# A change to a kernel

A Trainium2 kernel in raw Bass. Each change is traced through the code before it is run; then its result is given, and at the end why.

## The inputs

From the reference program:

~~~python
D_MODEL = 2048
BATCH = 1
SEQ = 1024
DEPTH = 1
CHUNK = 64
N_MEM = 256
EPS = 1e-6
ROPE_THETA = 10000.0
A_HEADS = 16
A_KV_HEADS = 2
A_GROUP = A_HEADS // A_KV_HEADS
A_HEAD_DIM = 64
A_WINDOW = 128
A_WIN_CHUNKS = A_WINDOW // CHUNK
A_WIDTH = A_HEADS * A_HEAD_DIM
B_HEADS = 4
B_NOPE = 128
B_ROPE = 64
B_V = 128
B_Q_RANK = 512
B_KV_RANK = 256
B_WIDTH = B_HEADS * B_V
Q_BLOCK = 128
M_HEADS = 4
M_HEAD_DIM = 128
M_WIDTH = M_HEADS * M_HEAD_DIM
MIX_WIDTH = A_WIDTH + B_WIDTH + M_WIDTH
IN_SPLITS = (A_WIDTH, A_KV_HEADS * A_HEAD_DIM, A_KV_HEADS * A_HEAD_DIM, A_WIDTH,
             B_Q_RANK, B_KV_RANK, B_ROPE, B_WIDTH,
             M_WIDTH, M_WIDTH)
IN_WIDTH = sum(IN_SPLITS)
kernel_name = 'hybrid_swa_mla_memxattn_gated_layer'
_drawn_inputs = setup_inputs
def setup_inputs(seed: int = 0) -> dict:
    key = jax.random.key(seed)
    ks = jax.random.split(key, 24)
    def nrm(k, shape, scale):
        return jax.random.normal(k, shape, dtype=jnp.float32) * scale
    def gain(k, shape):
        return 1.0 + 0.02 * jax.random.normal(k, shape, dtype=jnp.float32)
    x = nrm(ks[0], (BATCH, SEQ, D_MODEL), 1.0)
    mem = nrm(ks[1], (BATCH, N_MEM, D_MODEL), 1.0)
    offset = jax.random.randint(ks[2], (BATCH, 1), 0, 16, dtype=jnp.int32) * CHUNK
    positions = (offset + jnp.arange(SEQ, dtype=jnp.int32)[None, :]).astype(jnp.int32)
    return {
        'x': x,
        'mem': mem,
        'positions': positions,
        'g_in': gain(ks[3], (DEPTH, D_MODEL)),
        'w_in': nrm(ks[4], (DEPTH, D_MODEL, IN_WIDTH), D_MODEL ** -0.5),
        'a_g_q': gain(ks[5], (DEPTH, A_HEAD_DIM)),
        'a_g_k': gain(ks[6], (DEPTH, A_HEAD_DIM)),
        'a_sinks': nrm(ks[7], (DEPTH, A_HEADS), 0.5),
        'b_g_cq': gain(ks[8], (DEPTH, B_Q_RANK)),
        'b_w_q_up': nrm(ks[9], (DEPTH, B_Q_RANK, B_HEADS * (B_NOPE + B_ROPE)), B_Q_RANK ** -0.5),
        'b_g_ckv': gain(ks[10], (DEPTH, B_KV_RANK)),
        'b_w_kv_up': nrm(ks[11], (DEPTH, B_KV_RANK, B_HEADS * (B_NOPE + B_V)), B_KV_RANK ** -0.5),
        'b_g_q_nope': gain(ks[12], (DEPTH, B_NOPE)),
        'b_g_q_rope': gain(ks[13], (DEPTH, B_ROPE)),
        'b_g_k_nope': gain(ks[14], (DEPTH, B_NOPE)),
        'b_g_k_rope': gain(ks[15], (DEPTH, B_ROPE)),
        'm_g_mem': gain(ks[16], (DEPTH, D_MODEL)),
        'm_w_kv': nrm(ks[17], (DEPTH, D_MODEL, 2 * M_WIDTH), D_MODEL ** -0.5),
        'm_g_q': gain(ks[18], (DEPTH, M_HEAD_DIM)),
        'm_g_k': gain(ks[19], (DEPTH, M_HEAD_DIM)),
        'w_o': nrm(ks[20], (DEPTH, MIX_WIDTH, D_MODEL), MIX_WIDTH ** -0.5),
    }
def setup_inputs(seed=0):
    import zlib
    import numpy as np
    out = dict(_drawn_inputs(seed))
    spreads = {}
    factors = {'g_in': 8.0,
     'a_g_q': 8.0,
     'a_g_k': 8.0,
     'a_sinks': 8.0,
     'b_g_cq': 8.0,
     'b_g_ckv': 8.0,
     'b_g_q_nope': 8.0,
     'b_g_q_rope': 8.0,
     'b_g_k_nope': 8.0,
     'b_g_k_rope': 8.0,
     'm_g_mem': 8.0,
     'm_g_q': 8.0,
     'm_g_k': 8.0}
    for name, (base, spread) in spreads.items():
        noise = np.random.default_rng([zlib.crc32(name.encode()), seed]).standard_normal(out[name].shape)
        drawn = base * np.exp(spread * noise) if base else spread * noise
        out[name] = __import__('jax').numpy.asarray(drawn.astype(out[name].dtype))
    for name, factor in factors.items():
        out[name] = (out[name] * factor).astype(out[name].dtype)
    return out
~~~

## The kernel

This version passes the check below. Parts that the changes do not touch are left out, as marked.

~~~python
from contextlib import ExitStack
import concourse.bass as bass
import numpy as np
from concourse import mybir
F32 = mybir.dt.float32
F32R = mybir.dt.float32r
I32 = mybir.dt.int32
ALU = mybir.AluOpType
ACT = mybir.ActivationFunctionType
X = mybir.AxisListType.X
XY = mybir.AxisListType.XY
P = 128
D = 2048
SEQ = 1024
KT = D // P
# ... lines 16 to 39 left out
CPG = KT // 2
G_LAST = G_MEM0 - 1
CH_KR = G_LAST * CPG
CH_MEM = G_MEM0 * CPG + 2
CH_OUT = CH_MEM + 2 * CPG
NCH = CH_OUT + (D // HALF) * CPG
# ... lines 46 to 53 left out
        self.engine, self.sem, self.n = engine, sem, 0
# ... lines 55 to 60 left out
    before = [s.n for s in steps]
# ... lines 62 to 71 left out
def first(group):
    return CPG * group + (2 if group == G_LAST else 0)
def below(c, n):
    return c < n if isinstance(c, int) else True
def layer(nc, io):
    with ExitStack() as ctx:
        def sem(name):
            return ctx.enter_context(nc.semaphore(name))
# ... lines 80 to 120 left out
        T = at("T", [P, 8, HALF], F32, RT)
# ... lines 122 to 160 left out
        uq_hi = up_at("uq_hi", [P, 4, 768], F32R)
        uq_raw_at = R1 + 16384 + 12288
        uq_lo = up_at("uq_lo", [P, 4, 768], F32R)
        ukv_hi = up_at("ukv_hi", [P, 2, 1024], F32R)
        ukv_raw_at = R1 + 16384 + 24576 + 8192
        ukv_lo = up_at("ukv_lo", [P, 2, 1024], F32R)
        uq_raw = at("uq_raw", [P, 4, 768], F32, uq_raw_at)
        ukv_raw = at("ukv_raw", [P, 2, 1024], F32, ukv_raw_at)
# ... lines 169 to 191 left out
        ps = ctx.enter_context(nc.psum_tensor("ps", [P, 8, HALF], F32))
        def scratch(name, shape):
            return nc.dram_tensor(name, shape, F32, kind="Internal").ap()
        kv_s = scratch("kv_s", [SEQ, HALF])
        cq_s = scratch("cq_s", [SEQ, BQR])
        aq_s = scratch("aq_s", [SEQ, 2, HALF])
        mq_s = scratch("mq_s", [SEQ, HALF])
        gate_s = scratch("gate_s", [KT, P, SEQ])
        km_s = scratch("km_s", [NMEM, HALF])
        vm_s = scratch("vm_s", [NMEM, HALF])
        row_s = scratch("row_s", [3, SEQ])
        w_loaded = [sem(f"w_loaded{i}") for i in range(RAW)]
        hi_ready, lo_ready, w_used = sem("hi_ready"), sem("lo_ready"), sem("w_used")
        x0_loaded = [sem(f"x0_loaded{i}") for i in range(2)]
        x_loaded = [sem(f"x_loaded{i}") for i in range(KT // 2)]
        h_hi_ready, h_lo_ready = sem("h_hi_ready"), sem("h_lo_ready")
        sq_ready, sq_used, sum_ready = sem("sq_ready"), sem("sq_used"), sem("sum_ready")
        row_stored, col_loaded, col_ready = sem("row_stored"), sem("col_loaded"), sem("col_ready")
        rs_stored, rs_row_loaded = sem("rs_stored"), sem("rs_row_loaded")
        consts_loaded, pool_consts = sem("consts_loaded"), sem("pool_consts")
        angles_ready, trig_ready = sem("angles_ready"), sem("trig_ready")
        acc_done, acc_free, mem_done, mem_free = sem("acc_done"), sem("acc_free"), sem("mem_done"), sem("mem_free")
        t_square, t_ready = sem("t_square"), sem("t_ready")
        t_stored, ms_ready, rr_ready = sem("t_stored"), sem("ms_ready"), sem("rr_ready")
# ... lines 216 to 222 stand in the diff
        uq_loaded, ukv_loaded, up_hi, up_lo = sem("uq_loaded"), sem("ukv_loaded"), sem("up_hi"), sem("up_lo")
        u_loaded = [sem(f"u_loaded{i}") for i in range(2)]
        u_turned, u_chi, u_clo, u_up_q, u_up, u_sq = (
            sem("u_turned"), sem("u_chi"), sem("u_clo"), sem("u_up_q"), sem("u_up"), sem("u_sq"))
        u_q_out, u_kv_out = sem("u_q_out"), sem("u_kv_out")
        u_ms, u_rr, u_done, u_qn, u_kn, u_qr = (
            sem("u_ms"), sem("u_rr"), sem("u_done"), sem("u_qn"), sem("u_kn"), sem("u_qr"))
        u_qn_kept, u_kn_kept, u_qr_kept, qr_copied = (
            sem("u_qn_kept"), sem("u_kn_kept"), sem("u_qr_kept"), sem("qr_copied"))
        class Attention:
            def __init__(self, b):
                self.q_loaded = [sem(f"{b}_q_loaded{i}") for i in range(2)]
                self.gates_loaded = sem(f"{b}_gates_loaded")
                self.turned, self.qT = sem(f"{b}_turned"), sem(f"{b}_qT")
                self.scored, self.max, self.exp = sem(f"{b}_scored"), sem(f"{b}_max"), sem(f"{b}_exp")
                self.p, self.p_turned, self.pT = sem(f"{b}_p"), sem(f"{b}_p_turned"), sem(f"{b}_pT")
                self.pv, self.gated = sem(f"{b}_pv"), sem(f"{b}_gated")
        A, B, M = Attention("a"), Attention("b"), Attention("m")
        a_v_loaded = [sem(f"a_v_loaded{i}") for i in range(2)]
        kn_loaded, kn_turned, kn_kept = sem("kn_loaded"), sem("kn_turned"), sem("kn_kept")
        km_loaded, vm_loaded, km_turned, km_kept = sem("km_loaded"), sem("vm_loaded"), sem("km_turned"), sem("km_kept")
        res_loaded = [sem(f"res_loaded{i}") for i in range(2)]
        out_stored = sem("out_stored")
        N_CONSTS = 4
# ... lines 247 to 253 stand in the diff
        MEM_BANKS = ((3, 4), (5, 6))
        LAST_BANKS = (2, 3, 4, 5, 6, 7, 0, 1)
        BSTEPS = [(h, t) for h in range(BH) for t in range(TT)]
        def rotary_place(t):
            return (2, slice(0, 256)) if t < TT - 3 else (1, slice(256 * (t % 2), 256 * (t % 2) + 256))
        @block.sync
        def _(sp):
            def load_w(n, slot, first=False):
                if not first:
                    sp.wait_ge(hi_ready, n - (RAW - 1))
                    sp.wait_ge(lo_ready, n - (RAW - 1))
                sp.dma_start(w_raw[:, slot, :], io["w"][n]).then_inc(w_loaded[slot], 16)
            def load_x(k2):
                sp.dma_start(x_raw[:, 2 * k2:2 * k2 + 2, :],
                             io["xT"][2 * k2:2 * k2 + 2].rearrange("k p s -> p k s")).then_inc(x_loaded[k2], 16)
            load_w(0, 0, first=True)
            for k in range(2):
                sp.dma_start(x_raw[:, k, :], io["xT"][k]).then_inc(x0_loaded[k], 16)
            load_w(1, 1, first=True)
            load_x(1)
            load_w(2, 2, first=True)
            for k2 in range(2, KT // 2):
                load_x(k2)
            mid = CH_OUT // RAW * RAW
            with sp.Fori(1, mid // RAW) as i:
                for s in range(RAW):
                    load_w(i * RAW + s, s)
            n = mid
            while n < CH_OUT:
                load_w(n, n % RAW)
                n += 1
            sp.wait_ge(w_used, CH_MEM)
            for t in range(TT):
                if t >= 2:
                    sp.wait_ge(u_turned, t - 1)
                sp.dma_start(u_in[:, t % 2, 0:BQR], cq_s[t * P:(t + 1) * P, :]).then_inc(u_loaded[t % 2], 16)
                sp.dma_start(u_in[:, t % 2, BQR:], kv_s[t * P:(t + 1) * P, 256:]).then_inc(u_loaded[t % 2], 16)
            sp.wait_ge(w_used, CH_OUT)
            sp.wait_ge(t_stored, 16 * NPOST)
            sp.dma_start(a_kn[:], kv_s[:, 0:P].rearrange("(t p) n -> p t n", p=P)).then_inc(kn_loaded, 16)
            sp.dma_start(c_km[:], km_s.rearrange("(t p) n -> p t n", p=P)).then_inc(km_loaded, 16)
            aq = aq_s.rearrange("s a n -> s (a n)")
            def load_q(c, par):
                wait(sp, A.turned, c - 1)
                sp.dma_start(a_q[:, par, :], aq[bass.ds(c * CHUNK, CHUNK), :]).then_inc(A.q_loaded[par], 16)
            def load_v(c, par):
                wait(sp, A.pv, c - 1)
                row = max(c - 1, 0) if isinstance(c, int) else c - 1
                sp.dma_start(a_v[:, par, :], kv_s[bass.ds(row * CHUNK, P), P:2 * P]).then_inc(a_v_loaded[par], 16)
            def load_a(i):
                for par in range(2):
                    c = i * 2 + par
                    load_v(c, par)
                    if below(c + 4, NCHUNK):
                        load_q(c + 4, par)
                if isinstance(i, int) and i == 0:
                    sp.wait_ge(u_done, TT)
                    sp.dma_start(vM[:], vm_s.rearrange("(t p) n -> p t n", p=P)).then_inc(vm_loaded, 16)
                if isinstance(i, int) and i == 0:
                    sp.wait_ge(u_qr_kept, 2 * TT)
                    for o in range(2):
                        sp.dma_start(q_rope[64 - 64 * o:128 - 64 * o, :, o, :], q_rope[64 * o:64 * o + 64, :, o, :]
                                     ).then_inc(qr_copied, 16)
            load_q(0, 0)
            load_q(1, 1)
            load_q(2, 0)
            load_q(3, 1)
            pipelined(sp, NCHUNK // 2, load_a)
            def load_mq(t, par):
                wait(sp, M.turned, t - 1)
                sp.dma_start(c_q[:, par, :], mq_s[bass.ds(t * P, P), :]).then_inc(M.q_loaded[par], 16)
            sp.wait_ge(A.turned, NCHUNK)
            for t in range(6):
                load_mq(t, t % 2)
            sp.wait_ge(B.p_turned, len(BSTEPS))
# ... lines 329 to 336 left out
            with sp.Fori(n // RAW, NCH // RAW) as i:
# ... lines 338 to 342 left out
        def _(pool):
# ... lines 344 to 350 left out
            pool.dma_start(row_gains[:], io["rows"].to_broadcast([P, row_gains.shape[-1]])).then_inc(consts_loaded, 16)
            pool.dma_start(posi[:], io["positions"]).then_inc(consts_loaded, 16)
            for o in range(2):
                pool.dma_start(sinks[64 * o:64 * o + 64, :], io["sinks"][o:o + 1, :].to_broadcast([64, AJ])
# ... lines 355 to 373 left out
                                ALU.pow).then_inc(rr_ready, 1)
                roots[0] += 1
            pool.wait_ge(sq_used, KT)
            rms_col(0, sumsq[:], SEQ, rs_col)
            pool.dma_start(row_s[2].rearrange("(t p) -> p t", p=P), rs_col[:], allow_slow_non_contiguous=True
                           ).then_inc(rs_stored, 16)
            pool.wait_ge(rs_stored, 16)
            pool.dma_start(rs_row[:], row_s[2:3, :].to_broadcast([P, SEQ])).then_inc(rs_row_loaded, 16)
            rows = lambda a: a.rearrange("(t p) n -> p t n", p=P)
            for post in range(NTOK):
                if post in ROOTS:
                    root(ROOTS[post])
                if post < G_GATE0:
                    dst = {G_KV: kv_s, G_CQ: cq_s, G_AQ0: aq_s[:, 0, :], G_AQ1: aq_s[:, 1, :],
                           G_MQ: mq_s}[post]
                    dst, src = rows(dst), T[:]
                else:
                    j = 4 * (post - G_GATE0)
                    dst = gate_s[j:j + 4].rearrange("c p s -> p c s")
                    src = T[:].rearrange("p (c h) n -> p c (h n)", h=2)
                if post == NTOK - 1:
                    pool.wait_ge(w_used, first(G_LAST) + 2)
                    for q in range(4):
                        pool.dma_start(mem_raw[:, 4 * q:4 * q + 4, :], io["memT"][4 * q:4 * q + 4].rearrange("k p s -> p k s")
# ... lines 398 to 421 stand in the diff
                g.tensor_tensor(rr[:, 0:12], ss[:, 0:12], mhalf[:].to_broadcast([P, 12]), ALU.pow).then_inc(u_rr, 1)
            pool.wait_ge(u_up, TT)
            for i in range(NCHUNK // 2):
                wait(pool, A.gates_loaded, 16 * i)
                wait(pool, A.gated, 2 * i - 4)
                tok = slice(i * P, (i + 1) * P)
                pool.dma_start(mixed[:, 0:AJ, tok], gate_s[0:AJ, :, tok].rearrange("j p s -> p j s")
                               ).then_inc(A.gates_loaded, 16)
            for h in range(BH):
                wait(pool, B.gates_loaded, 16 * h)
                pool.wait_ge(A.gated, NCHUNK - 2 * (BH - h))
                pool.dma_start(mixed[:, AJ + h, :], gate_s[AJ + h]).then_inc(B.gates_loaded, 16)
            for i in range(TT // 2):
                wait(pool, M.gates_loaded, 16 * i)
                pool.wait_ge(B.gated, TT * (i + 1) - 1)
                tok = slice(2 * i * P, 2 * (i + 1) * P)
                pool.dma_start(mixed[:, AJ + BH:KT, tok], gate_s[AJ + BH:KT, :, tok].rearrange("j p s -> p j s")
                               ).then_inc(M.gates_loaded, 16)
            xr = io["x"].rearrange("(t p) n -> p t n", p=P)
            yr = io["y"].rearrange("(t p) n -> p t n", p=P)
            pool.wait_ge(M.gated, TT)
            for og in range(OUT_GROUPS + 2):
                if og >= 2:
                    buf = (S, T)[og % 2]
                    parts = 1 if og - 2 < OUT_GROUPS - 1 else 4
                    for part in range(parts):
                        a, b = TT * part // parts, TT * (part + 1) // parts
                        pool.wait_ge(acc_free, TT * (NTOK + og - 2) + b)
# ... lines 450 to 456 left out
        def gate_sigmoid(act, a, group):
            act.wait_ge(acc_free, TT * (group + 1))
            act.wait_ge(t_stored, 16 * group)
            a.activation(T[:], S[:], ACT.Sigmoid).then_inc(t_square, 1)
        @block.scalar
        def _(act):
            a = nc.scalar
            act.dma_start(cols[:], io["cols"]).then_inc(g_loaded, 16)
            def high(n):
                act.wait_ge(w_loaded[n % RAW], 16 * (n // RAW + 1))
                wait(act, w_used, n - SPLIT + 1)
                a.activation(w_hi[:, n % SPLIT, :], w_raw[:, n % RAW, :], ACT.Copy).then_inc(hi_ready, 1)
# ... lines 469 to 473 left out
            for c in range(CPG):
                high(c)
                for k in X_TILES[c]:
                    act.wait_ge(x_loaded[k // 2] if k >= 2 else x0_loaded[k], 16)
                    a.activation(h_hi[:, k, :], x_raw[:, k, :], ACT.Copy, scale=g_x[:, k:k + 1]).then_inc(h_hi_ready, 1)
# ... lines 479 to 482 left out
            def evacuate(group):
                if group == 0:
                    act.wait_ge(col_ready, 1)
                wait(act, t_ready, group)
                for t in range(TT):
                    if t < TT - 1:
                        act.wait_ge(acc_done, (TT - 1) * group + t + 1)
                    else:
                        act.wait_ge(w_used, CPG * (group + 1))
                    a.activation(S[:, t, :], ps[:, t, :], ACT.Copy, scale=rs_col[:, t:t + 1]).then_inc(acc_free, 1)
                if group == 0:
                    act.wait_ge(sq_used, KT)
                else:
                    act.wait_ge(t_stored, 16 * group)
                act.wait_ge(acc_free, TT * (group + 1))
                a.activation(T[:], S[:], ACT.Square).then_inc(t_square, 1)
            def memory_high(q):
                act.wait_ge(mem_loaded[q], 16)
                for k in range(4 * q, 4 * q + 4):
                    a.activation(m_hi[:, k, :], mem_raw[:, k, :], ACT.Copy, scale=g_mem[:, k:k + 1]
                                 ).then_inc(m_hi_ready, 1)
            def memory_square(t):
                act.wait_ge(mem_nat_loaded, 16)
                a.activation(m_nat[:, t, :], m_nat[:, t, :], ACT.Square, accum_out=ms_col[:, t:t + 1]).then_inc(m_summed, 1)
            for group in range(1, NTOK):
                if group == G_LAST:
                    high(CH_KR)
                    high(CH_KR + 1)
                for c in range(CPG):
                    high(first(group) + c)
                    if c == 0 and group - 1 < G_GATE0:
                        evacuate(group - 1)
                    if c == 0 and group == G_LAST:
                        act.wait_ge(w_used, CH_KR + 2)
                        a.activation(kr_a[:], ps[:, 0:2, :].rearrange("p a n -> p (a n)"), ACT.Copy).then_inc(kr_raw, 1)
                    if c == 1 and group == 1:
                        act.wait_ge(angles_ready, 1)
                        for tile in (sin, cos):
                            a.activation(tile[:], tile[:], ACT.Sin).then_inc(trig_ready, 1)
                    if c == 1 and group - 1 >= G_GATE0:
                        gate_sigmoid(act, a, group - 1)
                    if c >= 4 and group == G_LAST:
# ... lines 525 to 530 stand in the diff
                    act.wait_ge(t_stored, 16 * G_LAST)
                a.activation(T[:, 2 * q:2 * q + 2, :], S[:, 2 * q:2 * q + 2, :], ACT.Sigmoid).then_inc(gate_part, 1)
# ... lines 533 to 538 stand in the diff
                    act.wait_ge(kr_nat, 1)
                    a.activation(kr_c[:], kr_b[:, :, 0, :], ACT.Square).then_inc(kr_sq, 1)
            def up_in(t):
                act.wait_ge(u_turned, t + 1)
                wait(act, u_up, t - 1)
# ... lines 544 to 555 stand in the diff
                                 ).then_inc(mem_free, 1)
                if m == 0:
                    act.wait_ge(mem_free, 2)
                    a.activation(mk_sq[:], S[:, 0:2, :], ACT.Square).then_inc(t_square, 1)
                    for k in range(n + 3, n + 6):
# ... lines 561 to 577 stand in the diff
                             ).then_inc(u_q_out, 1)
                if between:
                    between()
                act.wait_ge(u_up, t + 1)
                a.activation(u_out[:, t % 2, 768:1280], ps[:, 4, :], ACT.Copy).then_inc(u_kv_out, 1)
                a.activation(vB[:, t, :], ps[:, 5, :], ACT.Copy).then_inc(u_kv_out, 1)
            def up_square(t):
                wait(act, u_kn, t - 1)
                act.wait_ge(u_q_out, t + 1)
                act.wait_ge(u_kv_out, 2 * (t + 1))
                a.activation(u_fin[:, t % 2], u_out[:, t % 2], ACT.Square).then_inc(u_sq, 1)
            def up_keep(t):
                act.wait_ge(u_qr, t + 1)
                for o in range(2):
                    rows = slice(64 * o, 64 * o + 64)
                    a.activation(q_rope[rows, :, o, t * P:(t + 1) * P],
                                 ps[rows, rotary_place(t)[0], rotary_place(t)[1]].rearrange("p (h s) -> p h s", h=2), ACT.Copy
                                 ).then_inc(u_qr_kept, 1)
                act.wait_ge(u_qn, t + 1)
                a.activation(qnT[:, :, t * P:(t + 1) * P], ps[:, 6, :].rearrange("p (h s) -> p h s", h=BH), ACT.Copy,
                             scale=g_qn).then_inc(u_qn_kept, 1)
            def keys_kept():
                act.wait_ge(kn_turned, 1)
                a.activation(a_kT[:], ps[:, 0:2, :].rearrange("p a n -> p (a n)"), ACT.Copy).then_inc(kn_kept, 1)
            def memory_keys_kept():
                act.wait_ge(km_turned, 1)
                a.activation(kmT[:].rearrange("p h s -> p (h s)"), ps[:, 0:2, :].rearrange("p a n -> p (a n)"), ACT.Copy
                             ).then_inc(km_kept, 1)
            banks = lambda a, b: ps[:, a:b, :].rearrange("p a n -> p (a n)")
            def turn_q(at_, c, par):
# ... lines 608 to 610 left out
                a.activation(qT[:, par].rearrange("p j s -> p (j s)"), ps[:, 0, :], ACT.Copy).then_inc(at_.qT, 1)
# ... lines 612 to 631 left out
            def keep_pT(at_, c, par):
# ... lines 633 to 636 left out
                a.activation(pT[:, par, 0:width], banks(6, 8)[:, 0:width], ACT.Copy).then_inc(at_.pT, 1)
# ... lines 638 to 682 left out
            def high_mixed(k):
                if k == AJ + BH:
                    act.wait_ge(M.gated, TT)
                a.activation(h_hi[:, k, :], mixed[:, k, :], ACT.Copy).then_inc(h_hi_ready, 1)
            def ahead(c):
                if isinstance(c, int) and TT - 4 <= c < TT - 1:
                    if c == TT - 4:
                        high(CH_OUT)
# ... lines 691 to 693 left out
            for c in range(1, CPG):
                for k in (2 * c, 2 * c + 1):
                    high_mixed(k)
                high(CH_OUT + c)
            for n in range(CH_OUT + CPG, NCH):
                high(n)
        @block.vector
        def _(dve):
# ... lines 702 to 706 left out
            def low(n):
                dve.wait_ge(hi_ready, n + 1)
                wait(dve, w_used, n - SPLIT + 1)
                v.tensor_tensor(w_lo[:, n % SPLIT, :], w_raw[:, n % RAW, :], w_hi[:, n % SPLIT, :].bitcast(F32),
                                ALU.subtract).then_inc(lo_ready, 1)
            dve.wait_ge(g_loaded, 16)
            do(v.memset(sumsq[:], 0.0))
            for c in range(CPG):
                low(c)
                for k in X_TILES[c]:
                    dve.wait_ge(sq_ready, k + 1)
                    dve.wait_ge(h_hi_ready, k + 1)
                    v.scalar_tensor_tensor(out=h_lo[:, k, :], in0=x_raw[:, k, :], scalar=g_x[:, k:k + 1],
                                           in1=h_hi[:, k, :].bitcast(F32), op0=ALU.mult, op1=ALU.subtract
# ... lines 721 to 724 left out
            def angles():
# ... lines 726 to 733 left out
                do(v.tensor_scalar(turns, turns, ROUND, None, ALU.subtract))
                for part in TWO_PI_PARTS:
                    do(v.tensor_scalar(rest, turns, part, None, ALU.mult))
                    do(v.tensor_tensor(sin[:], sin[:], rest, ALU.subtract))
                do(v.tensor_scalar(cos[:], sin[:], TWO_PI / 4, None, ALU.add))
                do(v.tensor_scalar(rest, cos[:], PI_BELOW, TWO_PI, ALU.is_gt, ALU.mult))
                do(v.tensor_tensor(cos[:], cos[:], rest, ALU.subtract))
                do(v.tensor_scalar(cos[:], cos[:], PI_BELOW, -PI_BELOW, ALU.min, ALU.max))
                v.tensor_scalar(sin[:], sin[:], PI_BELOW, -PI_BELOW, ALU.min, ALU.max).then_inc(angles_ready, 1)
            def tables(gain):
                lo, hi = gain[:, 0:32], gain[:, 32:64]
                for k, (f, part) in enumerate(((cos, lo), (sin, hi), (cos, hi), (sin, lo))):
                    steps.did(v.tensor_tensor(tab[:, k], f[:], part.unsqueeze(1).to_broadcast([P, TT, 32]), ALU.mult))
                steps.settle()
            def rotary(src, dst, n, k, tmp):
                x1, x2 = src[:, :, :, 0:32], src[:, :, :, 32:64]
                d1, d2 = dst[:, :, :, 0:32], dst[:, :, :, 32:64]
# ... lines 751 to 755 left out
                elif k == 2:
                    do(v.tensor_tensor(d1, d1, tmp, ALU.subtract))
# ... lines 758 to 780 left out
            def post(group):
# ... lines 782 to 803 left out
                elif group in (G_AQ0, G_AQ1):
# ... lines 805 to 820 left out
                    out.append(lambda: do(v.tensor_tensor(d1, d1, d2, ALU.subtract)))
# ... lines 822 to 843 left out
                out.append(lambda: (finish().then_inc(t_ready, 1), dve.wait_ge(t_ready, group + 1)))
                return out
            def gate_out(group):
                if group == G_GATE0:
                    dve.wait_ge(rs_row_loaded, 16)
                dve.wait_ge(t_ready, group)
                for i, b in enumerate(range(8) if group < G_LAST else LAST_BANKS):
                    if i < 7:
                        dve.wait_ge(acc_done, 7 * group + i + 1)
                    else:
                        dve.wait_ge(w_used, first(group) + CPG)
# ... lines 855 to 858 left out
            def low_kr(n):
                dve.wait_ge(hi_ready, n + 1)
                second = lambda a, slot: a[:, slot, :].rearrange("p (k o d) -> p k o d", o=2, d=BR)[:, :, 1, :]
                v.tensor_tensor(second(w_hi, n % SPLIT), second(w_raw, n % RAW), second(w_hi, n % SPLIT).bitcast(F32),
                                ALU.subtract).then_inc(lo_ready, 1)
            def memory_low(q):
                for k in range(4 * q, 4 * q + 4):
                    dve.wait_ge(m_hi_ready, k + 1)
                    v.scalar_tensor_tensor(out=m_lo[:, k, :], in0=mem_raw[:, k, :], scalar=g_mem[:, k:k + 1],
                                           in1=m_hi[:, k, :].bitcast(F32), op0=ALU.mult, op1=ALU.subtract
                                           ).then_inc(m_lo_ready, 1)
            for group in range(1, NTOK):
                todo = post(group - 1)
                if group == G_LAST:
                    low_kr(CH_KR)
                    gate_out(group - 1)
                    low_kr(CH_KR + 1)
                for c in range(CPG):
                    low(first(group) + c)
                    if c == 0 and G_GATE0 <= group - 1 < G_LAST - 1:
                        gate_out(group - 1)
                    if c >= 1:
                        for step in todo[2 * c - 2:2 * c]:
                            step()
                    if group == G_LAST and c == 3:
                        v.tensor_tensor(stack[:], ident[:, 0:BR], ident[:, BR:2 * BR], ALU.add).then_inc(stacked, 1)
# ... lines 885 to 890 stand in the diff
                return v.tensor_tensor(T[:, part, :], T[:, part, :], S[:, part, :], ALU.mult)
            low(CH_MEM)
            gate_out(G_LAST)
            for c in range(1, CPG):
                low(CH_MEM + c)
                if c == 2:
                    dve.wait_ge(kr_back, 1)
                    v.tensor_tensor(kr_b[:, :, 0, :], ps[:, 2, :].rearrange("p (t d) -> p t d", t=TT),
                                    rs_col[:].unsqueeze(2).to_broadcast([P, TT, BR]), ALU.mult).then_inc(kr_nat, 1)
                if c == 4:
                    tables(g_kr)
                if c == 3:
# ... lines 903 to 911 stand in the diff
                                       rr[:, 0:8].unsqueeze(2).to_broadcast([P, TT, BR]), ALU.mult))
                if c in (6, 7):
                    for k in range(3 * c - 18, 3 * c - 15):
                        rotary(kr_b[:], kr_d[:, :, 0:1, :], 1, k, kr_t[:])
            n = CH_MEM + CPG
            low(n)
            v.tensor_copy(kr_d[:, :, 1:2, :], kr_d[:, :, 0:1, :]).then_inc(kr_norm, 1)
            low(n + 1)
            def up_in(t):
                dve.wait_ge(u_chi, t + 1)
                v.tensor_tensor(c_lo[:, t % 2].rearrange("p k s -> p (k s)"),
# ... lines 923 to 929 stand in the diff
            mean_squares([(mk_sq[:].rearrange("p t (h d) -> p (t h) d", d=MD), 0, 8, MD)])
            low(n + 4)
            rooted()
            do(v.tensor_tensor(heads(S), heads(S), rr[:, 0:8].unsqueeze(2).to_broadcast([P, 8, MD]), ALU.mult))
# ... lines 934 to 948 stand in the diff
                rope, nope = u_fin[:, t % 2, 0:256], u_fin[:, t % 2, 256:1280]
                dve.wait_ge(u_sq, t + 1)
                wait(dve, u_rr, t)
                steps.did(v.tensor_reduce(ss[:, 0:8], nope.rearrange("p (h d) -> p h d", d=BN), X, ALU.add))
                steps.did(v.tensor_reduce(ss[:, 8:12], rope.rearrange("p (h d) -> p h d", d=BR), X, ALU.add))
                steps.settle()
                steps.did(v.tensor_scalar(ss[:, 0:8], ss[:, 0:8], 1.0 / BN, EPS, ALU.mult, ALU.add))
                steps.settle()
                v.tensor_scalar(ss[:, 8:12], ss[:, 8:12], 1.0 / BR, EPS, ALU.mult, ALU.add).then_inc(u_ms, 1)
            def up_norm(t):
                nope = lambda a: a[:, t % 2, 256:1280].rearrange("p (h d) -> p h d", d=BN)
                rope = lambda a: a[:, t % 2, 0:256].rearrange("p (h d) -> p h d", d=BR)
                dve.wait_ge(u_rr, t + 1)
                steps.did(v.tensor_tensor(rope(u_out), rope(u_out), rr[:, 8:12].unsqueeze(2).to_broadcast([P, 4, BR]),
                                          ALU.mult))
                steps.did(v.tensor_tensor(nope(u_fin), nope(u_out), rr[:, 0:8].unsqueeze(2).to_broadcast([P, 8, BN]),
                                          ALU.mult))
                steps.settle()
                x1, x2 = rope(u_out)[:, :, 0:32], rope(u_out)[:, :, 32:64]
                d1, d2 = rope(u_fin)[:, :, 0:32], rope(u_fin)[:, :, 32:64]
                table = lambda i: tab[:, i, t, :].unsqueeze(1).to_broadcast([P, BH, 32])
                steps.did(v.tensor_tensor(d1, x1, table(0), ALU.mult))
                steps.did(v.tensor_tensor(u_tmp[:, 0], x2, table(1), ALU.mult))
                steps.did(v.tensor_tensor(d2, x2, table(2), ALU.mult))
                steps.did(v.tensor_tensor(u_tmp[:, 1], x1, table(3), ALU.mult))
                steps.settle()
                steps.did(v.tensor_tensor(d1, d1, u_tmp[:, 0], ALU.subtract))
# ... lines 976 to 981 left out
            def maximum(at_, c, par, first=False):
                dve.wait_ge(at_.scored, c + 1)
                if at_ is A:
                    ins = a_maxima(par, first)
# ... lines 986 to 1022 left out
            def a_maxima(par, first=False):
                sc = ps[:, 2 + 2 * par:4 + 2 * par, :].rearrange("p a (g k) -> p (a g) k", k=P)
                if first:
# ... lines 1026 to 1028 left out
                steps.did(v.tensor_tensor(st[:, par, 4, :], sinks[:], st[:, par, 0, :], ALU.subtract))
# ... lines 1030 to 1066 left out
            maximum(A, 0, 0, first=True)
# ... lines 1068 to 1083 left out
            def low_mixed(k):
                dve.wait_ge(h_hi_ready, KT + k + 1)
                v.tensor_tensor(h_lo[:, k, :], mixed[:, k, :], h_hi[:, k, :].bitcast(F32), ALU.subtract
# ... lines 1087 to 1096 left out
            def add_residual(og):
                buf = (S, T)[og % 2]
                dve.wait_ge(res_loaded[og % 2], 16 * (og // 2 + 1))
                for t in range(TT):
                    if t < TT - 1:
                        dve.wait_ge(acc_done, (TT - 1) * (NTOK + og) + t + 1)
                    else:
                        dve.wait_ge(w_used, CH_OUT + CPG * (og + 1))
                    v.tensor_tensor(buf[:, t, :], ps[:, t, :], buf[:, t, :], ALU.add).then_inc(acc_free, 1)
            for c in range(1, CPG):
# ... lines 1107 to 1109 left out
            for n in range(CH_OUT + CPG, NCH):
                low(n)
                if (n - CH_OUT) % CPG == 0:
                    add_residual((n - CH_OUT) // CPG - 1)
            add_residual(OUT_GROUPS - 1)
        @block.tensor
        def _(pe):
# ... lines 1117 to 1121 left out
            def token_group(g, n0, tok_parts=None, gates=False, slot0=0, banks=tuple(range(8))):
                for c in range(CPG):
# ... lines 1124 to 1147 left out
                    ins.then_inc(w_used, 1)
            token_group(0, 0, tok_parts=0)
            with pe.Fori(1, G_GATE0) as g:
                token_group(g, g * CPG)
            with pe.Fori(G_GATE0, G_LAST) as g:
                token_group(g, g * CPG, gates=True)
            pe.wait_ge(acc_free, 8 * (G_LAST - 1) + 2)
            for k in range(KT):
                n, w = CH_KR + k // CPG, slice(k % CPG * P, (k % CPG + 1) * P)
                if k % CPG == 0:
# ... lines 1158 to 1164 left out
                if k % CPG == CPG - 1:
                    ins.then_inc(w_used, 1)
            token_group(G_LAST, first(G_LAST), gates=True, slot0=first(G_LAST) % SPLIT, banks=LAST_BANKS)
# ... lines 1168 to 1174 left out
            for m in range(2):
                for c in range(CPG):
                    n = CH_MEM + CPG * m + c
                    pe.wait_ge(lo_ready, n + 1)
                    for kk in range(2):
# ... lines 1180 to 1182 left out
                        for t in range(2):
                            if k == 0:
                                pe.wait_ge(acc_free, 8 * G_LAST + 3 if m == 0 else 8 * NTOK)
                            tok, w = slice(t * P, (t + 1) * P), slice(kk * HALF, (kk + 1) * HALF)
                            ins = three(ps[:, MEM_BANKS[m][t], :], m_hi[:, k, tok], m_lo[:, k, tok], w_hi[:, n % SPLIT, w],
                                        w_lo[:, n % SPLIT, w], k == 0, k == KT - 1)
                            if k == KT - 1 and t == 0:
                                ins.then_inc(mem_done, 1)
                    ins.then_inc(w_used, 1)
                    if (m, c) == (0, 1):
                        pe.wait_ge(pool_consts, 1)
                        pe.wait_ge(kr_raw, 1)
                        pe.wait_ge(stacked, 1)
                        for t in range(TT):
                            ins = mm(ps[:, 2, t * BR:(t + 1) * BR], kr_a[:, t * P:(t + 1) * P], stack[:], start=True,
                                     stop=True)
                        ins.then_inc(kr_back, 1)
                    if (m, c) == (1, 6):
                        up_in(0)
                    if (m, c) == (1, 3):
                        pe.wait_ge(kr_norm, 1)
                        pe.wait_ge(mem_free, 2)
                        for t in range(TT):
                            ins = turn(ps[:, 3 + t // 4, t % 4 * P:(t % 4 + 1) * P],
                                       kr_d[:, t].rearrange("p a d -> p (a d)"), ident[:])
                        ins.then_inc(kr_turned, 1)
            def up(t, between=None):
                hi, lo = c_hi[:, t % 2], c_lo[:, t % 2]
# ... lines 1211 to 1217 stand in the diff
                for k in range(4):
                    for out, a, b in ((ps[:, 3, :], 0, 512), (ps[:, 2, 256:512], 512, 768)):
                        ins = three(out, hi[:, k, :], lo[:, k, :], uq_hi[:, k, a:b], uq_lo[:, k, a:b], k == 0, k == 3)
                ins.then_inc(u_up_q, 1)
                if between:
                    between()
                wait(pe, u_kv_out, 2 * t)
                for k in range(2):
                    for bank, a, b in ((4, 0, 512), (5, 512, 1024)):
                        ins = three(ps[:, bank, :], hi[:, 4 + k, :], lo[:, 4 + k, :], ukv_hi[:, k, a:b],
                                    ukv_lo[:, k, a:b], k == 0, k == 1)
                ins.then_inc(u_up, 1)
            def up_back(t):
                bank, cols = rotary_place(t)
                rotary = ps[:, bank, cols]
                fin = u_fin[:, t % 2]
                pe.wait_ge(u_done, t + 1)
                wait(pe, u_qr_kept, 2 * t)
                wait(pe, u_q_out, min(t + 3, TT))
                for h in range(2):
                    ins = turn(rotary[:, h * P:(h + 1) * P], fin[:, h * P:(h + 1) * P], ident[:])
                ins.then_inc(u_qr, 1)
                wait(pe, u_qn_kept, t)
                for h in range(BH):
# ... lines 1242 to 1415 left out
            token_group(NTOK, CH_OUT, tok_parts=KT, slot0=CH_OUT % SPLIT)
            with pe.Fori(1, OUT_GROUPS) as og:
                token_group(og + NTOK, og * CPG + CH_OUT, slot0=CH_OUT % SPLIT)
def kernel(x, mem, positions, g_in, w_in, a_g_q, a_g_k, a_sinks, b_g_cq, b_w_q_up, b_g_ckv, b_w_kv_up, b_g_q_nope,
# ... lines 1420 to 1431 left out
    def chunks(a):
        a = a.reshape(CPG, 2, P, -1, HALF)
# ... lines 1434 to 1436 left out
    stream = np.concatenate([
        front[:CH_KR],
        np.concatenate([kr, kr], 1).reshape(2, CPG, P, P).transpose(0, 2, 1, 3).reshape(2, P, CPG * P),
# ... lines 1440 to 1448 left out
    arrays = {
        "w": stream, "xT": tiles(x0.T), "memT": tiles(mem0.T), "mem": tiles(mem0), "x": x0,
        "w_q_up": tiles(q_up), "w_kv_up": tiles(kv_up),
# ... lines 1452 to 1460 left out
    sent, io = {}, {}
    for name, a in arrays.items():
        a = np.ascontiguousarray(a)
        sent[f"in_{name}"] = a
        io[name] = nc.dram_tensor(f"in_{name}", a.shape, mybir.dt.from_np(a.dtype), kind="ExternalInput").ap()
    io["y"] = nc.dram_tensor("out_y", (SEQ, D), F32, kind="ExternalOutput").ap()
    layer(nc, io)
    r = run_bass_kernel_spmd(nc, [sent], core_ids=[0])
    return r.results[0]["out_y"].reshape(1, SEQ, D)
~~~

## The check

Each version is built for the chip and then run in the instruction-level simulator with its race detector on. The run must end, and the outputs must be finite and agree with the reference within bounds. A version can fail by a data race, a semaphore race, a deadlock, NaN or inf, wrong values, a read of memory that it has not written, or a refusal by the build. The simulator fills memory that was never written with NaN and refuses most reads of bytes that still belong to an earlier tile.

## Change 1, to the kernel above

~~~diff
--- before.py
+++ after.py
@@ -216,7 +216,7 @@
         dve_sem, pool_sem = sem("dve_steps"), sem("pool_steps")
         mem_loaded = [sem(f"mem_loaded{i}") for i in range(4)]
         m_hi_ready, m_lo_ready, m_summed = sem("m_hi_ready"), sem("m_lo_ready"), sem("m_summed")
-        mem_nat_loaded, gate_part = sem("mem_nat_loaded"), sem("gate_part")
+        mem_nat_loaded, gate_part, gate_done = sem("mem_nat_loaded"), sem("gate_part"), sem("gate_done")
         g_loaded, stacked = sem("g_loaded"), sem("stacked")
         kr_raw, kr_back, kr_nat, kr_sq, kr_norm, kr_turned, kr_kept = (
             sem("kr_raw"), sem("kr_back"), sem("kr_nat"), sem("kr_sq"), sem("kr_norm"), sem("kr_turned"), sem("kr_kept"))
@@ -247,7 +247,7 @@
         block = ctx.enter_context(nc.Block())
         NTOK = G_MEM0
         POST_MEM = NTOK
-        NPOST = NTOK + 2
+        NPOST = NTOK + 5
         ROOTS = {G_KV: 24, G_CQ: 8, G_AQ0: 64, G_AQ1: 64, G_MQ: 32}
         OUT_GROUPS = D // HALF
         X_TILES = ((0, 1), (2, 3), (4, 5, 6), (7, 8, 9), (10, 11, 12), (13, 14, 15), (), ())
@@ -398,24 +398,25 @@
                                        ).then_inc(mem_loaded[q], 16)
                     pool.wait_ge(w_used, first(G_LAST) + 4)
                     pool.dma_start(m_nat[:], io["mem"].rearrange("t p n -> p t n")).then_inc(mem_nat_loaded, 16)
+                    pool.wait_ge(w_used, first(G_LAST) + 5)
+                    pool.dma_start(uq_raw[:], io["w_q_up"].rearrange("k p n -> p k n")).then_inc(uq_loaded, 16)
+                    pool.wait_ge(w_used, first(G_LAST) + 7)
+                    pool.dma_start(ukv_raw[:], io["w_kv_up"].rearrange("k p n -> p k n")).then_inc(ukv_loaded, 16)
                     pool.wait_ge(m_summed, 2)
                     steps.did(g.tensor_scalar(ms_col[:], ms_col[:], 1.0 / D, EPS, ALU.mult, ALU.add))
                     steps.settle()
                     g.tensor_tensor(ms_col[:], ms_col[:], mhalf[:].to_broadcast([P, 2]), ALU.pow).then_inc(col_ready, 1)
                     root(8)
-                pool.wait_ge(t_ready, post + 1)
-                pool.dma_start(dst, src).then_inc(t_stored, 16)
-            pool.wait_ge(w_used, CH_MEM)
-            for q in range(2):
-                pool.wait_ge(w_used, CH_MEM + CPG - 1 + q)
-                pool.dma_start(uq_raw[:, 2 * q:2 * q + 2, :], io["w_q_up"][2 * q:2 * q + 2].rearrange("k p n -> p k n")
-                               ).then_inc(uq_loaded, 16)
+                if post < NTOK - 1:
+                    pool.wait_ge(t_ready, post + 1)
+                    pool.dma_start(dst, src).then_inc(t_stored, 16)
+                else:
+                    for q in range(4):
+                        pool.wait_ge(gate_done, q + 1)
+                        pool.dma_start(dst[:, q, :], src[:, q, :]).then_inc(t_stored, 16)
             root(8)
-            for q in range(2):
-                pool.wait_ge(w_used, CH_MEM + CPG + 2 + q)
-                pool.dma_start(ukv_raw[:, q, :], io["w_kv_up"][q]).then_inc(ukv_loaded, 16)
             for m in range(2):
-                pool.wait_ge(t_ready, POST_MEM + m + 1)
+                pool.wait_ge(t_ready, POST_MEM + m)
                 pool.dma_start(rows(km_s if m == 0 else vm_s), mk_out[:] if m == 0 else T[:, 0:2, :]).then_inc(t_stored, 16)
             for t in range(TT):
                 pool.wait_ge(u_ms, t + 1)
@@ -525,6 +526,14 @@
                         memory_high(c - 4)
                     if c >= 6 and group == G_LAST:
                         memory_square(c - 6)
+            def up_high(part):
+                if part < 2:
+                    act.wait_ge(uq_loaded, 16)
+                    hi, raw = uq_hi[:, 2 * part:2 * part + 2, :], uq_raw[:, 2 * part:2 * part + 2, :]
+                else:
+                    act.wait_ge(ukv_loaded, 16)
+                    hi, raw = ukv_hi[:, part - 2, :], ukv_raw[:, part - 2, :]
+                a.activation(hi, raw, ACT.Copy).then_inc(up_hi, 1)
             def gate_sigmoid_part(q):
                 if q == 0:
                     act.wait_ge(acc_free, TT * NTOK)
@@ -533,6 +542,8 @@
             high(CH_MEM)
             for c in range(1, CPG):
                 high(CH_MEM + c)
+                if c >= 5:
+                    up_high(c - 5)
                 if c <= 4:
                     gate_sigmoid_part(c - 1)
                 if c == 3:
@@ -544,12 +555,14 @@
                 a.activation(c_hi[:, t % 2].rearrange("p k s -> p (k s)"),
                              ps[:, 0:2, :].rearrange("p a n -> p (a n)")[:, 0:768], ACT.Copy).then_inc(u_chi, 1)
             n = CH_MEM + CPG
-            for k in range(n, n + 3):
+            high(n)
+            up_high(3)
+            for k in range(n + 1, n + 3):
                 high(k)
             for m in range(2):
                 if m == 0:
                     act.wait_ge(col_ready, 2)
-                act.wait_ge(t_ready, NTOK + m)
+                act.wait_ge(gate_done, 4) if m == 0 else act.wait_ge(t_ready, NTOK)
                 for t in range(2):
                     act.wait_ge(mem_done, m + 1) if t == 0 else act.wait_ge(w_used, CH_MEM + CPG * (m + 1))
                     a.activation(S[:, t, :], ps[:, MEM_BANKS[m][t], :], ACT.Copy, scale=ms_col[:, t:t + 1]
@@ -561,17 +574,13 @@
                         high(k)
                     act.wait_ge(kr_turned, 1)
                     a.activation(krT[:], ps[:, 3:5, :].rearrange("p a n -> p (a n)"), ACT.Copy).then_inc(kr_kept, 1)
-                    act.wait_ge(uq_loaded, 32)
-                    a.activation(uq_hi[:], uq_raw[:], ACT.Copy).then_inc(up_hi, 1)
                     high(n + 6)
-                    act.wait_ge(ukv_loaded, 32)
-                    a.activation(ukv_hi[:], ukv_raw[:], ACT.Copy).then_inc(up_hi, 1)
                     high(n + 7)
                     up_in(0)
             def up_out(t, between=None):
                 if t == 0:
                     act.wait_ge(t_ready, NTOK)
-                    act.wait_ge(t_stored, 16 * NTOK)
+                    act.wait_ge(t_stored, 16 * (NTOK + 3))
                 act.wait_ge(u_up_q, t + 1)
                 wait(act, u_done, t - 1)
                 a.activation(u_out[:, t % 2, 0:768], ps[:, 2:4, :].rearrange("p a n -> p (a n)")[:, 256:1024], ACT.Copy
@@ -885,6 +894,13 @@
                     if group == G_LAST and c >= 4:
                         memory_low(c - 4)
                 assert len(todo) <= 2 * (CPG - 1)
+            def up_low(part):
+                dve.wait_ge(up_hi, part + 1)
+                if part < 2:
+                    lo, raw, hi = (u[:, 2 * part:2 * part + 2, :] for u in (uq_lo, uq_raw, uq_hi))
+                else:
+                    lo, raw, hi = (u[:, part - 2, :] for u in (ukv_lo, ukv_raw, ukv_hi))
+                v.tensor_tensor(lo, raw, hi.bitcast(F32), ALU.subtract).then_inc(up_lo, 1)
             def gate_part_out(q):
                 dve.wait_ge(gate_part, q + 1)
                 part = slice(2 * q, 2 * q + 2)
@@ -903,9 +919,7 @@
                     dve.wait_ge(kr_sq, 1)
                     mean_squares([(kr_c[:], 0, 8, BR)])
                 if c in (2, 3, 5, 6):
-                    ins = gate_part_out((2, 3, 5, 6).index(c))
-                    if c == 6:
-                        ins.then_inc(t_ready, 1)
+                    gate_part_out((2, 3, 5, 6).index(c)).then_inc(gate_done, 1)
                 if c == 5:
                     rooted()
                     do(v.tensor_tensor(kr_b[:, :, 0, :], kr_b[:, :, 0, :],
@@ -923,7 +937,9 @@
                                 ps[:, 0:2, :].rearrange("p a n -> p (a n)")[:, 0:768],
                                 c_hi[:, t % 2].rearrange("p k s -> p (k s)").bitcast(F32), ALU.subtract
                                 ).then_inc(u_clo, 1)
+            up_low(0)
             low(n + 2)
+            up_low(1)
             low(n + 3)
             heads = lambda a: a[:, 0:2, :].rearrange("p t (h d) -> p (t h) d", d=MD)
             dve.wait_ge(t_square, NTOK)
@@ -934,15 +950,13 @@
             v.tensor_tensor(mk_out[:].rearrange("p t (h d) -> p (t h) d", d=MD), heads(S), g_mk.unsqueeze(1).to_broadcast([P, 8, MD]), ALU.mult
                             ).then_inc(t_ready, 1)
             low(n + 5)
+            up_low(2)
             low(n + 6)
-            dve.wait_ge(up_hi, 1)
-            v.tensor_tensor(uq_lo[:], uq_raw[:], uq_hi[:].bitcast(F32), ALU.subtract).then_inc(up_lo, 1)
+            up_low(3)
             low(n + 7)
             up_in(0)
-            dve.wait_ge(up_hi, 2)
-            v.tensor_tensor(ukv_lo[:], ukv_raw[:], ukv_hi[:].bitcast(F32), ALU.subtract).then_inc(up_lo, 1)
             dve.wait_ge(mem_free, 4)
-            dve.wait_ge(t_stored, 16 * (NTOK + 1))
+            dve.wait_ge(t_stored, 16 * (NTOK + 4))
             v.tensor_copy(T[:, 0:2, :], S[:, 0:2, :]).then_inc(t_ready, 1)
             tables(g_qr)
             def up_squares(t):
@@ -1211,7 +1225,7 @@
                 pe.wait_ge(u_clo, t + 1)
                 if t == 0:
                     pe.wait_ge(kr_kept, 1)
-                    pe.wait_ge(up_lo, 2)
+                    pe.wait_ge(up_lo, 4)
                     pe.wait_ge(mem_free, 4)
                 wait(pe, u_q_out, t)
                 wait(pe, u_qr_kept, 2 * (t - 2))
~~~

### Trace

1. Hunks in diff order.
 - Semaphore `gate_done` is added.
 - `NPOST` goes from `NTOK + 2` to `NTOK + 5`.
 - Pool: `uq_raw` and `ukv_raw` each get one load, inside the last post. The last gate store is cut into four, each waiting on `gate_done`. The waits for the `km_s`/`vm_s` stores drop by one.
 - ACT: `up_high(part)` is added in four parts. The `m` loop waits on `gate_done` 4 or `t_ready` NTOK. The old whole-tile copies go, and `up_out(0)` waits for `t_stored` 16*(NTOK+3).
 - DVE: `up_low(part)` is added, each gate part increments `gate_done`, the old subtractions go, and the wait before the `T` copy becomes 16*(NTOK+4).
 - PE: `up_lo` 2 becomes 4.

2. Count of `t_ready`. Posts 0 to NTOK-2 bring it to NTOK-1. The old last gate part made NTOK, the memory keys NTOK+1, the values NTOK+2. Now the keys make NTOK and the values NTOK+1. Pool's `pool.wait_ge(t_ready, POST_MEM + m)` gives NTOK for `mk_out` and NTOK+1 for `T[:, 0:2, :]`: each names its producer. ACT for m = 1 waits NTOK, the keys, which is when DVE has finished with `S`. For m = 0 ACT waits `gate_done` 4, when all four products have read `S`. The renumbering is consistent in the printed lines.

3. Count of `t_stored`. NTOK-1 full stores precede, then four quarter stores, then keys, then values: NTOK-1+6 = NTOK+5 = `NPOST`. SP's `16 * NPOST` is the exact total. The DVE wait 16*(NTOK+4) is everything before the values store, which itself needs the `t_ready` of that same DVE copy. It therefore cannot be met early.

4. Can `up_out(0)` pass 16*(NTOK+3) before all quarters land? The keys store may be in flight beside the fourth quarter, since Pool waits for no store's completion between them. The Trainium skill warns that two DMAs in flight on one semaphore can fill each other's count. In the earlier version the same pair, gate store then keys store, stood behind 16*NTOK with no completion wait between them, and that text passed. The new text keeps the same pair but has four smaller stores. The exposure is not proven closed, yet likely the change does not create it: ACT reached `up_out` only after the keys there as well. It remains a residual risk.

5. Quarter shapes. `dst` is `gate_s[j:j+4]` seen as [128, 4, 1024], and `src` is `T` seen as [128, 4, 1024]. Quarter q is `T[:, 2q:2q+2, :]`, exactly the `part` that `gate_part_out(q)` writes. First trip q = 0 waits `gate_done` 1 (c = 2); q = 1 waits 2 (c = 3); last q = 3 waits 4 (c = 6). The product instruction itself carries the increment, so data and signal agree.

6. Does loading `uq_raw` early hit live activation tiles? `uq_raw` starts at R1+28672 and is 4*768*4 = 12288 bytes, ending at R1+40960. `ukv_raw` starts at R1+49152 and is 8192 bytes, ending at R1+57344. If R1 holds one of the 16 tiles of 1024 fp32 (4096 bytes per `k`), these are k = 7 to 9 and k = 12, 13. Chunk c appears to use k = 2c and 2c+1. `w_used` at first(G_LAST)+5 frees k = 0 to 9, and +7 frees k = 0 to 13. Both thresholds fit with no byte to spare, under that layout. The base R1 stands in lines left out.

7. Does `uq_raw` overlap `m_nat`? `m_nat` is loaded at +4, and ACT squares it at c = 6 and 7. Pool now loads `uq_raw` before `pool.wait_ge(m_summed, 2)`. If `m_nat` were at R1+16384, its 16384 bytes would reach R1+32768 and collide with `uq_raw`. Its address is in a part left out, so this cannot be closed. The printed waits are sized to the `k` tiles, which speaks for a placement in the other half, but that is only an inference.

8. Does `uq_hi` or `ukv_hi` get written early over live data? With `up_at` allocating in order, `uq_hi` covers R1+16384 to 28672 and `ukv_hi` R1+40960 to 49152. ACT writes part 0 after `high(CH_MEM + 5)`, which waits `w_used` >= CH_MEM+6-SPLIT; with a SPLIT of at most 6 the last token group is done. Part 2 comes two chunks later still. The old copy stood after `kr_turned`, so a rotary-key buffer laid over these bytes would break. Those addresses are not printed either.

9. In-place use. The old text already took `uq_lo` at the address of `uq_raw`, so `up_low(part)` overwrites its own input element by element. It waits `up_hi >= part + 1`, and ACT emits parts 0, 1, 2, 3 in order, so ACT's read of each slice is complete. Parts touch disjoint slices, so later raw slices remain intact. PE needs `up_lo` 4: all four increments exist.

10. Deadlock across the new order.
 - Pool: memory loads, weight loads, `m_summed`, root for kr, four quarters, root for keys. The added `w_used` waits need PE's seventh chunk at most, which needs hi/lo chunks and Pool's earlier loads and stores.
 - ACT: `up_high(0..2)` at c = 5, 6, 7 wait for loads that Pool has already issued by then. `up_high(3)` follows `high(n)`.
 - DVE: `up_low(0)` and `up_low(1)` come before `low(n + 2)` and `low(n + 3)`, and their ACT halves come before `high(n + 1)`. `up_low(2)` and `up_low(3)` likewise wait for earlier ACT work.
 - `rooted()` at c = 5 needs Pool's kr root, which stands before the `gate_done` waits. The keys root stands after `gate_done` 4, raised at c = 6, before DVE reaches the keys.
 No cycle appears.

11. Removed waits. Pool's old `w_used` waits guarded only the two weight loads. The Pool work after them has its own `ms_ready`-type and `t_ready` gates. `uq_loaded` and `ukv_loaded` each get one DMA, so a wait of 16 is the full count.

12. Operands: ACT and DVE parts are SBUF slices with matching shapes, [128, 2, 768] and [128, 1024]. Pool only issues DMAs into and out of SBUF. All are legal.

13. Weighing. Counts, shapes and order close. The riskiest new access is Pool's write of `uq_raw` during the last token group, closed against the matmuls by `pool.wait_ge(w_used, first(G_LAST) + 5)` if R1 holds the 4096-byte tiles. The open points are the unseen address of `m_nat` and of the rotary-key buffers; if one overlaps, a data race would be met first. The forecast is a pass.

Verdict before the run: it passes the check (chance of passing: 75 in 100).

### Result

The version failed with a semaphore race.

~~~text
SemaphoreRace: Activation (I-1023) waits for semaphore $136 t_stored >= 192, which can be met by Pool (I-420) (incremented it to 144), Pool (I-422) (incremented it to 160), Pool (I-424) (incremented it to 176), Pool (I-426) (incremented it to 192) and also by Pool (I-422) (incremented it to 160), Pool (I-424) (incremented it to 176), Pool (I-426) (incremented it to 192), Pool (I-430) (incremented it to 208): on hardware the wait may pass after either.
~~~

## Trying a fix

Step 4 found it: with NTOK 9, `up_out(0)` waits for `t_stored` 192, the quarter stores counted to 144, 160, 176 and 192 by Pool I-420 to I-426. The keys store I-430 (208) waits for none of them. Counting it too, `16 * (NTOK + 4)`, closes this without a Pool stall.

~~~diff
--- before.py
+++ after.py
@@ -581,5 +581,5 @@
                 if t == 0:
                     act.wait_ge(t_ready, NTOK)
-                    act.wait_ge(t_stored, 16 * (NTOK + 3))
+                    act.wait_ge(t_stored, 16 * (NTOK + 4))
                 act.wait_ge(u_up_q, t + 1)
                 wait(act, u_done, t - 1)
~~~

The wait now needs 208, all stores through the keys. Only the values store, to 224, stays uncounted, and it follows the DVE copy that itself waits for 208, so it is ordered after the counted increments. No cycle arises: the keys become ready before ACT's second memory evacuation, which precedes `up_out(0)`. The remaining risk is an overlap at unseen addresses, such as `m_nat` or a rotary-key buffer under the earlier weight loads and splits. Chance of passing: 77 in 100.

The patched version passed the check.

The pass confirms that at 208 the wait can no longer be met without a quarter store; the patched version was not run on a chip. The patch cures the fault. ACT now also waits for the keys store; whether anything else needs that order rests on addresses that are not printed. The early weight loads and split halves stay in place. The unseen addresses showed no fault in this run.

## Why change 1 failed

The deciding rule is that an increment that a wait does not count, and that could fill the count in place of a counted one, must be ordered after the wait or after the counted increments. The keys store's increment to 208 is ordered after neither. The Trainium skill's DMA page warns likewise of in-flight DMAs sharing a semaphore.

On a chip one lagging engine's quarter could be covered by other engines' later increments, so the wait could pass early (not run). If `u_out` lies over `T`, the quarter's store may then read overwritten bytes; the address of `u_out` is not printed.

The trace in hindsight. Step 4 asked the right question, "Can `up_out(0)` pass 16*(NTOK+3) before all quarters land?", then set the warning aside with "the change does not create it", because the older pair had passed. A pass is not an ordering. Step 13 then left this out of its open points and named a data race instead; its "Counts, shapes and order close" is false for the order of the keys store.

In the printed lines of the kernel that passed, one gate store and the keys store also incremented `t_stored` around ACT's wait for `16 * NTOK`, but Pool issued the `uq_raw` and `ukv_raw` loads between them and ACT waited for those loads first; why the checker was silent there is not settled. Step 3's count holds, and so does its closing of DVE's 16*(NTOK+4), the threshold that ACT takes in the patched version.

To carry over. When a wait counts DMAs on a semaphore that a later DMA also increments, check that each uncounted increment that could fill the count in place of a counted one is ordered after the wait or after the increments that it counts. Where one is ordered after neither, put a completion wait before the later DMA, give it a semaphore of its own, or raise the threshold to count it.
